# A change to a kernel

A Trainium2 kernel in Tile. Each change is traced through the code before it is run; then its result is given, and at the end why.

## The inputs

From the reference program:

~~~python
D_MODEL = 1024
BATCH = 1
SEQ = 512
DEPTH = 2
DEC_BATCH = 8
DEC_SEQ = 4
PAST_LEN = 4096
PAGE_SIZE = 128
N_BRANCH = 4
MIX_W = D_MODEL // N_BRANCH
POOL_WINDOWS = (2, 4, 8, 16)
POOL_GROUPS = len(POOL_WINDOWS)
POOL_GW = MIX_W // POOL_GROUPS
POOL_PAST = max(POOL_WINDOWS) - 1
RET_HEADS = 4
RET_DK = MIX_W // RET_HEADS
RET_DV = MIX_W // RET_HEADS
RET_CHUNK = 128
ROPE_BASE = 10000.0
SC_WIDTH = 3
RWKV_HEADS = 4
RWKV_HD = MIX_W // RWKV_HEADS
LORA_W = 64
LORA_A = 64
LORA_G = 128
RWKV_COLS = 3 * MIX_W + LORA_W + LORA_A + LORA_G
D_FF = 2816
FFN_WIDTH = 3
NORM_EPS = 1e-6
GN_EPS = 1e-6
RWKV_LN_EPS = 64e-5
L2_EPS = 1e-12
COL_POOL = 0
COL_RET = COL_POOL + MIX_W
COL_SC = COL_RET + 4 * MIX_W
COL_RWKV = COL_SC + 3 * MIX_W
COL_GATE = COL_RWKV + RWKV_COLS
IN_COLS = COL_GATE + N_BRANCH * D_MODEL
kernel_name = 'hybrid_pool_ret_sconv_rwkv7_step'
~~~

The reference program's inputs, by name, type and shape:

~~~text
x_prompt: float32 [1, 512, 1024]
x_sample: float32 [8, 4, 1024]
c_prompt: float32 [1, 1024]
c_sample: float32 [8, 1024]
state_pool: float32 [2, 8, 15, 256]
state_ret: float32 [2, 8, 4, 64, 64]
state_sconv: float32 [2, 8, 2, 256]
state_shift: float32 [2, 8, 1024]
state_wkv: float32 [2, 8, 4, 64, 64]
state_ffn: float32 [2, 8, 2, 5632]
w_ada: float32 [2, 1024, 6144]
b_ada: float32 [2, 6144]
norm1_g: float32 [2, 1024]
norm2_g: float32 [2, 1024]
w_in: float32 [2, 1024, 7168]
pool_w: float32 [2, 4, 64, 64]
pool_scale: float32 [2, 256]
sc_w: float32 [2, 3, 256]
rw_mu: float32 [2, 1024]
rw_w0: float32 [2, 256]
rw_w_lora: float32 [2, 64, 256]
rw_a0: float32 [2, 256]
rw_a_lora: float32 [2, 64, 256]
rw_g_lora: float32 [2, 128, 256]
rw_k_k: float32 [2, 256]
rw_k_a: float32 [2, 256]
rw_r_k: float32 [2, 4, 64]
rw_ln_g: float32 [2, 256]
rw_ln_b: float32 [2, 256]
w_br: float32 [2, 4, 256, 1024]
w_out: float32 [2, 1024, 1024]
w_up: float32 [2, 1024, 5632]
ffn_w: float32 [2, 3, 5632]
w_down: float32 [2, 2816, 1024]
final_g: float32 [1024]
~~~

## The kernel

This version passes the check below. Parts that the changes do not touch are left out, as marked.

~~~python
import math
from contextlib import ExitStack
import numpy as np
import concourse.bass as bass
import concourse.tile as tile
from concourse import mybir
from concourse._compat import with_exitstack
F32 = mybir.dt.float32
F32R = mybir.dt.float32r
AF = mybir.ActivationFunctionType
ALU = mybir.AluOpType
MUL, ADD, SUB, MAX = ALU.mult, ALU.add, ALU.subtract, ALU.max
D = 1024
SEQ = 512
NB = 8
DT = 4
TOK = SEQ + NB * DT
HALF = TOK // 2
# ... lines 19 to 21 left out
D_G, D_S, D_P = 12, 12, 18
# ... lines 23 to 28 left out
C_IDENT, C_ONES, C_BONES, C_TRI, C_TRS, C_MSK, C_MSS, C_RETM, C_RETS, C_MST, C_BM, C_INVC, C_INVW, C_G512, C_G4, C_STK = (
    0, 128, 256, 416, 544, 576, 640, 704, 832, 864, 896, 904, 934, 936, 938, 384)
NCST = 940
P_G1, P_G2, P_BADA, P_PSC, P_SCW, P_MU, P_A0, P_KK, P_KA, P_RK, P_LNG, P_LNB, P_FFW, P_FG = (
    0, 8, 16, 64, 66, 72, 80, 82, 84, 86, 88, 90, 92, 224)
NPAR = 232
@with_exitstack
def tile_hybrid_step(ctx: ExitStack, tc: tile.TileContext, io: dict):
    nc = tc.nc
    V, S, G, PE = nc.vector, nc.scalar, nc.gpsimd, nc.tensor
    L = io["wst"].shape[0]
    cnt = [0]
    def nm(s):
        cnt[0] += 1
# ... lines 43 to 49 stand in the diff
    psd = ctx.enter_context(tc.tile_pool(name="psd", bufs=3, space=bass.MemoryType.PSUM))
    psm = ctx.enter_context(tc.tile_pool(name="psm", bufs=5, space=bass.MemoryType.PSUM))
    def T4(dt=F32, w=(4, TOK)):
        return t4p.tile([128, *w], dt, tag="t4", name=nm("t4"))
    def ZR(n=562, dt=F32):
        return zrp.tile([128, n], dt, tag="zr", name=nm("zr"))
    def PM():
        return psm.tile([128, 512], F32, tag="m", name=nm("pm"))
    def PD():
        return psd.tile([128, 512], F32, tag="d", name=nm("pd"))
# ... lines 60 to 62 left out
    S.dma_start(sc, io["ct"])
    cst = base.tile([128, NCST], F32, name="cst")
    S.dma_start(cst[:, 0:C_TRI], io["cst"][:, 0:C_TRI])
    ident = cst[:, C_IDENT:C_IDENT + 128]
# ... lines 67 to 73 stand in the diff
    EPS6, EPSL, ZERO = eps[:, 3:4], eps[:, 1:2], eps[:, 2:3]
    pars = []
    for l in range(L):
        pars.append(parp.tile([128, NPAR], F32, tag="par", name=nm("par")))
    S.dma_start(pars[0], io["par"][0])
    wloaded = {}
    extra_pools = {}
    def load_unit(l, u):
        raw = wp.tile([128, 1024], F32, tag="raw", name=nm("raw"), bufs=3)
        nc.sync.dma_start(raw, io["wst"][l, u])
        dst = extra_pools.get((l, u))
        if dst is None:
            hi = wp.tile([128, 1024], F32R, tag="whi", name=nm("whi"))
            lo = wp.tile([128, 1024], F32R, tag="wlo", name=nm("wlo"))
        else:
            hi, lo = dst()
        S.copy(hi, raw)
        (G if (l, u) in ((0, 1), (0, 2)) else V).tensor_tensor(out=lo, in0=raw, in1=hi, op=SUB)
# ... lines 92 to 101 left out
    def mm3(ps, w, s, x, first, last):
# ... lines 103 to 105 left out
        PE.matmul(ps, lhsT=a, rhs=xh, start=first, stop=False)
        PE.matmul(ps, lhsT=a, rhs=xl, start=False, stop=False)
        PE.matmul(ps, lhsT=b, rhs=xh, start=False, stop=last)
        nmm[0] += 3
# ... lines 110 to 129 stand in the diff
            step(e)
    HS = [(0, HALF), (HALF, TOK)]
    def unit(w, s0, xs, half):
        ps = PD()
        c0, c1 = HS[half]
        n = len(xs)
        for k, (xh, xl) in enumerate(xs):
            mm3(ps[:, :HALF], w, s0 + k, (xh[:, c0:c1], xl[:, c0:c1]), k == 0, k == n - 1)
        return ps
    sgc = ZR(256)
    S.activation(sgc, sc.rearrange("p k j -> p (k j)"), AF.Sigmoid)
    V.tensor_tensor(out=sc.rearrange("p k j -> p (k j)"), in0=sc.rearrange("p k j -> p (k j)"), in1=sgc, op=MUL)
    mods = [parp.tile([128, 48, 9], F32, tag="mod", name=nm("mod")) for _ in range(L)]
    scl = [parp.tile([128, 2, 8, 9], F32, tag="scl", name=nm("scl")) for _ in range(L)]
    def scales(l, secs, ks):
        m = mods[l].rearrange("p (s k) j -> p s k j", k=8)
        for i, (q, pg) in enumerate(((1, P_G1), (4, P_G2))):
# ... lines 147 to 151 left out
        ps = PM()
# ... lines 153 to 172 left out
        ps = PM()
# ... lines 174 to 195 left out
    def ada_load(l, sec, ns):
        def f(k):
            if ns == 1:
                t = wp.tile([128, 1024], F32, tag="raw", name=nm("raw"), bufs=3)
            else:
                t = T4(w=(2176,))[:, 0:2048]
# ... lines 202 to 204 left out
    def ada_all(l, secs, ns):
        for q in secs[::ns]:
            yield from ada(l, q, ns, ada_load(l, q, ns))
    def xk(xt, k):
        return xt[k // 4][:, k % 4, :]
    def sum_sq(acc, x):
        sq = ZR(x.shape[1])
        S.activation(sq, x, AF.Square)
        if acc is None:
# ... lines 214 to 241 stand in the diff
        S.activation(u[:, :npc], u[:, :npc], AF.Identity, bias=shA[:, k, 0:1], scale=sA[:, k, 0:1])
        if half == 1:
            us = smp(u[:, npc:HALF])
            V.tensor_tensor(out=us, in0=us, in1=sA[:, k, 1:9].unsqueeze(2).broadcast_to([128, NB, DT]), op=MUL)
            V.tensor_tensor(out=us, in0=us, in1=shA[:, k, 1:9].unsqueeze(2).broadcast_to([128, NB, DT]), op=ADD)
# ... lines 247 to 266 stand in the diff
    def both_halves(run, norm):
        ng = None
        for half in range(2):
            acc = None
            for m in range(8):
                acc = sum_sq(acc, run(m, half))
            if ng:
                finish(ng)
            ng = spawn(norm(half, acc), 24)
        return ng
    def new_hh():
        return [T4(F32R) for _ in range(4)]
    def ops_of(hh):
        return [(hh[k // 4][:, k % 4, :], hh[2 + k // 4][:, k % 4, :]) for k in range(8)]
    def residual(xt, m, ps, half, gate):
        c0, c1 = HS[half]
        npc = HALF if half == 0 else SEQ - HALF
        x = xk(xt, m)
        V.scalar_tensor_tensor(out=x[:, c0:c0 + npc], in0=ps[:, :npc], scalar=gate[:, m, 0:1], in1=x[:, c0:c0 + npc],
                               op0=MUL, op1=ADD)
        if half == 1:
            t = ZR(32)
            V.tensor_tensor(out=smp(t), in0=smp(ps[:, npc:HALF]),
                            in1=gate[:, m, 1:9].unsqueeze(2).broadcast_to([128, NB, DT]), op=MUL)
            V.tensor_tensor(out=x[:, SEQ:TOK], in0=x[:, SEQ:TOK], in1=t, op=ADD)
        return x[:, c0:c1]
    def par_rows(par):
# ... lines 294 to 299 stand in the diff
            PE.matmul(ps[:, :HALF], lhsT=bones, rhs=src_halves[:, c0:c1], start=True, stop=True)
            if floor is not None:
                V.tensor_scalar(out=out[:, c0:c1], in0=ps[:, :HALF], scalar1=floor, scalar2=None, op0=MAX)
                S.activation(out[:, c0:c1], out[:, c0:c1], AF.Ln, bias=ZERO)
            else:
                S.activation(out[:, c0:c1], ps[:, :HALF], AF.Ln, bias=bias, scale=scale)
    def exp_half(out):
        S.activation(out[:, 0:TOK], out[:, 0:TOK], AF.Exp, scale=-0.5)
    def split_hilo(src, hi, lo):
        S.copy(hi, src)
        V.tensor_tensor(out=lo, in0=src, in1=hi, op=SUB)
    def rwkv(l, za, zb, M, yD):
        par = pars[l]
        kkb = T4()
        lora = M["lora"]
        sgt = T4(w=(2176,))
# ... lines 316 to 341 left out
        rss = []
        for p in range(2):
            rs = ZR(TOK)
            ln_bones(sqs[p], TOK, None, None, rs, floor=1e-24)
            rss.append(rs)
        for p, rs in enumerate(rss):
# ... lines 348 to 358 left out
        LG = [T4(w=(17, 2, 64)) for _ in range(2)]
        BK = T4(w=(17, 2, 64))
        dec = M["dec"]
        def products(T):
            n = 128 if T < 4 else 32
            nch = n // 32
            st = 32 if T < 4 else DT
            t0 = T * 128
            psc = PM()
            for p in range(2):
                rhs = cst[:, C_TRI:C_TRI + 128] if T < 4 else cst[0:32, C_TRS:C_TRS + 32]
                PE.matmul(psc[:, n * p:n * (p + 1)], lhsT=sig[0:n, T, 128 * p:128 * p + 128], rhs=rhs, start=True, stop=True)
            pv = psc[:, 0:2 * n]
            e1 = ZR(512)
            E = e1[:, 0:2 * n].rearrange("p (q x) -> p q x", q=2)
            Ei = e1[:, 256:256 + 2 * n].rearrange("p (q x) -> p q x", q=2)
            S.activation(e1[:, 0:2 * n], pv, AF.Exp)
            S.activation(e1[:, 256:256 + 2 * n], pv, AF.Exp, scale=-1.0)
            G.tensor_copy(dec[:, :, 4 * T:4 * T + n // st], E[:, :, st - 1::st])
            for q in range(2):
                r = par_rows(q)
                o = LG[q][r, 4 * T:4 * T + nch, :, :]
# ... lines 381 to 398 stand in the diff
            bkv = bkn
            if T < 4:
                bkn = products(T + 1)
            psA = PM()
            psB = PM()
            for c in range(nch):
                for p in range(2):
                    cc = (c * 2 + p) * 64
                    for q in range(2):
                        r = par_rows(q)
                        PE.matmul(psB[kv_rows(q), cc:cc + 64], lhsT=bkv[r, p, c].rearrange("r w t -> r (w t)"),
                                  rhs=ident[r, 64 * q:64 * q + 64], start=True, stop=True)
            for c in range(nch):
                for p in range(2):
                    cc = (c * 2 + p) * 64
                    for q in range(2):
                        r = par_rows(q)
                        PE.matmul(psA[kv_rows(q), cc:cc + 64], lhsT=bkv[r, p, c].rearrange("r w t -> r (w t)"),
                                  rhs=LG[q][r, 4 * T + c, p, :], start=True, stop=True)
            S.copy(BK[:, 4 * T:4 * T + nch, :, :].rearrange("r c p t -> r (c p t)"), psB[:, 0:nch * 128])
            mc = C_MSK if T < 4 else C_MSS
            for q in range(2):
                r = kv_rows(q)
                V.tensor_tensor(
                    out=LG[q][r, 4 * T:4 * T + nch, :, :].rearrange("r c p t -> r (c p) t"),
                    in0=psA[r, 0:nch * 128].rearrange("r (x t) -> r x t", t=64),
                    in1=cst[r, mc:mc + 64].unsqueeze(1).broadcast_to([64, 2 * nch, 64]), op=MUL)
# ... lines 426 to 437 stand in the diff
            V.tensor_tensor(out=rk, in0=zb[:, p, :], in1=za[:, 2 + p, :], op=MUL)
            rks.append(rk)
        yield 20
        psA2 = PM()
# ... lines 442 to 449 stand in the diff
                ps = PM()
# ... lines 451 to 464 stand in the diff
        X = zaf[:, 1024:1536].rearrange("p (s t) -> p s t", t=32)
        tm = zaf[:, 1536:2048].rearrange("p (s t) -> p s t", t=32)
        nc.sync.dma_start(Nb[0:64], scr1)
        nc.sync.dma_start(Nb[64:128], scr1)
# ... lines 469 to 492 stand in the diff
            V.tensor_tensor(out=tm[:, 0:nq, 0:m], in0=X[:, 0:nq, s:s + 1].broadcast_to([128, nq, m]),
                            in1=Nb[:, s:s + 1, s + 1:32].broadcast_to([128, nq, m]), op=MUL)
            V.tensor_tensor(out=X[:, 0:nq, s + 1:32], in0=X[:, 0:nq, s + 1:32], in1=tm[:, 0:nq, 0:m], op=ADD)
        for s in range(31):
            substitute(s)
            if s % 2:
# ... lines 499 to 549 stand in the diff
        P0 = None
        g0s = None
        yield 42
        for ch in range(16):
            T, c = ch // 4, ch % 4
            if c == 0:
# ... lines 556 to 577 stand in the diff
                    r = kv_rows(q)
                    PE.matmul(psP[par_rows(q), 64 * p:64 * p + 64], lhsT=BK[r, ch, p, :], rhs=Z[q][r, c % 2, p, :],
# ... lines 580 to 586 stand in the diff
            Pt = M["pool"].tile([128, 2, 64], F32, tag="pt", name=nm("pt"), bufs=2)
            if Pn is None:
                V.tensor_copy(Pt, pP)
            else:
                V.tensor_tensor(out=Pt, in0=pP, in1=Pn, op=ADD)
            Pn = M["pool"].tile([128, 2, 64], F32, tag="pn", name=nm("pn"), bufs=2)
            if ch < 15:
                Zt, cn = (Z, 1) if c % 2 == 0 else (Zn, 0)
                for q in range(2):
                    r = par_rows(q)
                    V.tensor_tensor(out=Zt[q][r, cn], in0=Pt[r], in1=db[r], op=MUL)
            G.tensor_tensor(out=Pn, in0=Pt, in1=db, op=MUL)
            if c == 3:
                S.copy(yv[:, :, T * 128:T * 128 + 128], pY)
            if c % 2:
                Z = Zn
            if ch == 14:
                psG0 = PM()
                g0v = psG0[:, 0:128].rearrange("r (p w b t) -> r p w b t", p=2, w=2, t=DT)
                for p in range(2):
                    for b in range(NB):
                        for q in range(2):
                            r = par_rows(q)
                            PE.matmul(g0v[r, p, :, b, :], lhsT=P0[p][r, 64 * b:64 * b + 64],
                                      rhs=LG[q][r, 16, p, :].rearrange("r (w b t) -> r w b t", w=2, t=DT)[:, :, b, :],
                                      start=True, stop=True)
                g0 = ZR(128)
                S.copy(g0, psG0[:, 0:128])
                g0s = g0.rearrange("r (p w x) -> r p w x", p=2, w=2)
            yield D_P
        G.dma_start(io["o_wkv_p"][l], Pn)
# ... lines 618 to 633 stand in the diff
            for q in range(2):
                r = kv_rows(q)
                V.tensor_tensor(out=Zx[r].rearrange("r (b i) -> r b i", b=NB),
# ... lines 637 to 654 stand in the diff
            G.tensor_tensor(out=pb, in0=pb, in1=dec[:, p, 16:24].unsqueeze(2).broadcast_to([128, NB, 64]), op=MUL)
            G.dma_start(io["o_wkv_s"][l, :, p], P0[p])
        M["scan_done"] = True
        yield 12
        rss = [ZR(TOK) for _ in range(2)]
        for p in range(2):
            y = yv[:, p, :]
            for c0, c1 in HS:
                ps = PM()
                PE.matmul(ps[:, :HALF], lhsT=bones, rhs=y[:, c0:c1], start=True, stop=True)
                V.scalar_tensor_tensor(out=y[:, c0:c1], in0=ps[:, :HALF], scalar=-1.0 / 64, in1=y[:, c0:c1], op0=MUL, op1=ADD)
            S.activation(rss[p], y, AF.Square)
        yield 30
        for rs in rss:
            ln_bones(rs, TOK, 1.0 / 64, EPSL, rs)
        for rs in rss:
            exp_half(rs)
# ... lines 672 to 682 left out
    def retention(l, p, rt, M, yB):
        vk = T4(w=(2176,))
        vt = vk[:, 0:512].rearrange("j (T e) -> j T e", T=4)
# ... lines 686 to 688 left out
        S0 = ZR(512)
        G.dma_start(S0, io["s_ret"][l, :, p])
        for src, dst in ((2, vt), (1, kt)):
            ps = PM()
            for T in range(4):
                PE.transpose(ps[:, 128 * T:128 * T + 128], rt[:, src, 128 * T:128 * T + 128], ident)
            S.copy(dst.rearrange("j T e -> j (T e)"), ps)
        sms = []
        pss = [PM(), PM()]
        for T in range(4):
            for q in range(2):
                r = par_rows(q)
                PE.matmul(pss[q][:, 128 * T:128 * T + 128], lhsT=rt[r, 1, 128 * T:128 * T + 128],
                          rhs=rt[r, 0, 128 * T:128 * T + 128], start=True, stop=True)
        for ps in pss:
            sm = ZR(512)
# ... lines 705 to 711 stand in the diff
            r = par_rows(q)
            PE.matmul(ps[32 * q:32 * q + 32, 0:32], lhsT=rt[r, 1, SEQ:TOK], rhs=rt[r, 0, SEQ:TOK], start=True, stop=True)
        for i, src in enumerate((2, 1)):
            for q in range(2):
                r = par_rows(q)
                PE.matmul(pv[32 * q:32 * q + 32, 64 * i:64 * i + 64], lhsT=rt[r, src, SEQ:TOK], rhs=ident[r, 64 * q:64 * q + 64],
                          start=True, stop=True)
        pst = PM()
        for T in range(4):
            for q in range(2):
                PE.matmul(pst[par_rows(q), 64 * T:64 * T + 64], lhsT=kt[:, T, par_rows(q)], rhs=vt[:, T, par_rows(q)],
                          start=True, stop=True)
        sms_s = ZR(32)
        V.tensor_tensor(out=sms_s[0:64], in0=ps[0:64, 0:32], in1=cst[0:64, C_RETS:C_RETS + 32], op=MUL)
        vks = ZR(128)
        S.copy(vks[0:64], pv[0:64, 0:128])
        V.tensor_copy(Sb[:, 1], pst[:, 0:64])
        for T in range(1, 4):
            V.tensor_tensor(out=Sb[:, T + 1], in0=pst[:, 64 * T:64 * T + 64], in1=Sb[:, T], op=ADD)
        S.activation(Sb[:, 0], Sb[:, 4], AF.Copy, scale=cst[:, C_G512 + p:C_G512 + p + 1])
        G.dma_start(io["o_ret_p"][l, :, p], Sb[:, 0])
        Vx = ZR(512)
# ... lines 734 to 740 stand in the diff
                r = par_rows(q)
                PE.matmul(psO[r, 128 * T:128 * T + 128], lhsT=vt[:, T, r], rhs=sms[q][:, 128 * T:128 * T + 128],
                          start=(T == 0), stop=(T == 0), skip_group_check=True)
        for T in range(1, 4):
            for q in range(2):
                r = par_rows(q)
                PE.matmul(psO[r, 128 * T:128 * T + 128], lhsT=Sb[r, T, :], rhs=rt[r, 0, 128 * T:128 * T + 128],
                          start=False, stop=True, skip_group_check=True)
        psC = PM()
        psO2 = PM()
        for b in range(NB):
            for q in range(2):
                r = par_rows(q)
                PE.matmul(psC[r, 4 * b:4 * b + 4], lhsT=S0[r, 64 * b:64 * b + 64], rhs=rt[r, 0, SEQ + 4 * b:SEQ + 4 * b + 4],
                          start=True, stop=True)
        for q in range(2):
            r = par_rows(q)
            PE.matmul(psO2[r, 0:32], lhsT=vks[32 * q:32 * q + 32, 0:64], rhs=sms_s[32 * q:32 * q + 32, :], start=True, stop=True)
        psX = PM()
        for q in range(2):
            rr = slice(32 * q, 32 * q + 32)
            PE.matmul(psX[par_rows(q), :], lhsT=vks[rr, 64:128], rhs=Vx[rr], start=True, stop=True)
        S.copy(o[:, 0:SEQ], psO)
        S.copy(o[:, SEQ:TOK], psC[:, 0:32])
        V.tensor_tensor(out=o[:, SEQ:TOK], in0=psO2[:, 0:32], in1=o[:, SEQ:TOK], op=ADD)
        sq = ZR(TOK)
        S.activation(sq, o, AF.Square)
        V.tensor_tensor(out=S0, in0=psX, in1=S0, op=ADD)
        S.activation(S0, S0, AF.Copy, scale=cst[:, C_G4 + p:C_G4 + p + 1])
        G.dma_start(io["o_ret_s"][l, :, p], S0)
        yield 24
        rs = ZR(TOK)
        ln_bones(sq, TOK, 1.0 / 64, EPS6, rs)
        exp_half(rs)
        V.tensor_tensor(out=o, in0=o, in1=rs, op=MUL)
        V.tensor_tensor(out=o, in0=o, in1=rt[:, 3, :], op=MUL)
        if p == 0:
            yB.append(T4(F32R))
        split_hilo(o, yB[0][:, 2 * p, :], yB[0][:, 2 * p + 1, :])
# ... lines 780 to 790 stand in the diff
            fn(dst[:, pad:pad + HALF], ps[:, :HALF], slice(0, HALF))
        else:
            n = SEQ - HALF
            fn(dst[:, pad + HALF:pad + SEQ], ps[:, :n], slice(HALF, SEQ))
            d = dst[:, pad + SEQ:pad + SEQ + NB * (pad + DT)].rearrange("p (b t) -> p b t", b=NB)
            fn(d[:, :, pad:pad + DT], smp(ps[:, n:HALF]), None)
    def first_units(k):
        xh, xl = hh[k // 4][:, k % 4, :], hh[2 + k // 4][:, k % 4, :]
        for half in range(2):
            c0, c1 = HS[half]
# ... lines 801 to 803 left out
    xt = [T4(), T4()]
    for i in range(4):
        nc.sync.dma_start(xt[i // 2][:, 2 * (i % 2):2 * (i % 2) + 2], io["xT"][:, 2 * i:2 * i + 2])
    raws = []
    def raw_first(k):
        raws.append(T4(w=(2176,)))
# ... lines 810 to 813 left out
    sbs = T4(w=(2176,))
    for k in range(3, 4):
        raw_first(k)
    acc = None
# ... lines 818 to 828 stand in the diff
        if k + 4 < 8:
            raw_first(k + 4)
        if k:
            next(afs[k])
        if k >= 2:
            first_units(k - 2)
        next(afs[k])
        for half in range(2):
            x = xk(xt, k)[:, HS[half][0]:HS[half][1]]
            V.tensor_tensor(out=x, in0=x, in1=rss[half], op=MUL)
            modulate(x, k, half, scl[0][:, 0], mods[0][:, 0:8, :], hh)
    nc.sync.dma_start(cst[:, C_TRI:NCST], io["cst"][:, C_TRI:NCST])
    for k in range(6, 8):
        first_units(k)
    for l in range(1, L):
        nc.sync.dma_start(pars[l], io["par"][l])
    xsrc = io["xT"]
    for l in range(L):
        par = pars[l]
        mod = mods[l]
        mctx = ExitStack()
        mp = mctx.enter_context(tc.tile_pool(name=f"mix{l}", bufs=1, reuse_waits="tile"))
        M = {"pool": mp}
        ld = nc.sync if l == 0 else G
        M["lora"] = mp.tile([128, 768], F32, name=nm("lora"))
# ... lines 854 to 862 stand in the diff
        M["rkb"] = mp.tile([128, 2, 128], F32, name=nm("rkb"))
        M["nkk"] = mp.tile([128, 2], F32, name=nm("nkk"))
        G.tensor_scalar(out=M["nkk"], in0=par[:, P_KK:P_KK + 2], scalar1=-1.0, scalar2=None, op0=MUL)
        omm = mp.tile([128, 8], F32, name=nm("omm"))
        spo = mp.tile([128, 2, NB, 15], F32, name=nm("spo"))
        ld.dma_start(spo, io["s_pool"][l])
        ssc = mp.tile([128, 2, NB, 2], F32, name=nm("ssc"))
        ld.dma_start(ssc, io["s_sc"][l])
        ssh = mp.tile([128, 8, NB], F32, name=nm("ssh"))
        ld.dma_start(ssh, io["s_shift"][l])
        osh = mp.tile([128, 8, 9], F32, name=nm("osh"))
        osc = mp.tile([128, 2, 9, 2], F32, name=nm("osc"))
        opo = mp.tile([128, 2, 9, 15], F32, name=nm("opo"))
        G.tensor_scalar(out=M["oma"], in0=par[:, P_KA:P_KA + 2], scalar1=-1.0, scalar2=1.0, op0=MUL, op1=ADD)
        G.tensor_scalar(out=omm, in0=par[:, P_MU:P_MU + 8], scalar1=-1.0, scalar2=1.0, op0=MUL, op1=ADD)
        for p in range(2):
            G.tensor_scalar(out=M["rkb"][:, p, :], in0=bones, scalar1=par[:, P_RK + p:P_RK + p + 1], scalar2=None, op0=MUL)
        hops = ops_of(hh)
        za, zb = T4(), T4()
# ... lines 882 to 906 left out
        else:
            ws = [getw(l, u) for u in range(4)]
            for half in range(2):
                for i in range(4):
                    evac_rw(i, unit(ws[i], 0, hops, half), half)
                finish(ng)
# ... lines 913 to 915 left out
            for half in range(2):
                evac_rw(i, unit(w, 0, hops, half), half)
        ui = 8
# ... lines 919 to 925 stand in the diff
            cv = ZR(560)
            S.activation(cv, u[:, 0:560], AF.Copy, scale=wcol(0))
            V.scalar_tensor_tensor(out=cv, in0=u[:, 1:561], scalar=wcol(1), in1=cv, op0=MUL, op1=ADD)
            V.scalar_tensor_tensor(out=cv, in0=u[:, 2:562], scalar=wcol(2), in1=cv, op0=MUL, op1=ADD)
            return cv
        for j, uid in enumerate(SC_UNITS):
# ... lines 932 to 934 left out
            for half in range(2):
                c0, c1 = HS[half]
                ps = unit(w, 0, hops, half)
                if kind == "C":
                    if half == 0:
                        scs["C"] = ZR(TOK)
                    S.copy(scs["C"][:, c0:c1], ps[:, :HALF])
                elif kind == "h":
# ... lines 943 to 971 left out
        acc = []
        mix = None
        def gates(ys, first, last, hooks=()):
# ... lines 975 to 977 left out
            def project(m, wb, gss):
# ... lines 979 to 983 left out
                for half in range(2):
                    c0, c1 = HS[half]
                    gs = gss[half]
# ... lines 987 to 995 left out
            for m in range(8):
# ... lines 997 to 1002 left out
                for half in range(2):
                    ps = unit(w, 0, hops, half)
                    gs = ZR(HALF)
# ... lines 1006 to 1061 left out
        for j, uid in enumerate(RET_UNITS):
# ... lines 1063 to 1067 left out
            rt = rts[p]
# ... lines 1069 to 1073 left out
            for half in range(2):
                c0, c1 = HS[half]
                ps = unit(w, 0, hops, half)
                if kind < 2:
                    S.copy(qn[:, c0:c1], ps[:, :HALF])
                elif kind == 2:
                    S.copy(rt[:, 2, c0:c1], ps[:, :HALF])
                else:
                    sg = ZR(HALF)
                    S.activation(sg, ps[:, :HALF], AF.Sigmoid)
                    V.tensor_tensor(out=rt[:, 3, c0:c1], in0=ps[:, :HALF], in1=sg, op=MUL)
            if kind < 2:
                for blk in range(4):
                    S.dma_start(qs[32 * blk:32 * blk + 32, :], qn[32 * (blk ^ 1):32 * (blk ^ 1) + 32, :])
                V.tensor_tensor(out=qn, in0=qn, in1=tb[0], op=MUL)
                G.tensor_tensor(out=qs, in0=qs, in1=tb[1], op=MUL)
                V.tensor_tensor(out=rt[:, kind, :], in0=qn, in1=qs, op=ADD)
            if kind == 3:
# ... lines 1092 to 1097 stand in the diff
        def extra(i):
            def f():
                if i < 2:
                    return (wop.tile([128, 1024], F32R, name=nm("woh")), wop.tile([128, 1024], F32R, name=nm("wol")))
                t = T4(F32R, w=(2176,))
# ... lines 1103 to 1106 left out
        xt = [T4(), T4()]
        for i in range(2):
            nc.sync.dma_start(xt[i], xsrc[:, 4 * i:4 * i + 4])
# ... lines 1110 to 1121 left out
        fp = fctx.enter_context(tc.tile_pool(name=f"ffn{l}", bufs=1, reuse_waits="tile"))
# ... lines 1123 to 1215 left out
        else:
            finish(both_halves(down(3), lambda half, acc: norm_final(xt, half, acc)))
        fctx.close()
def _constants():
# ... lines 1220 to 1222 left out
    c[:, C_IDENT:C_IDENT + 128] = np.eye(128)
# ... lines 1224 to 1229 left out
    c[:32, C_TRS:C_TRS + 32] = KAPPA * (same4 & (j[:, None] <= j[None, :]))
    c[:, C_MSK:C_MSK + 32] = r[:, None] < j[None, :]
    c[:, C_MSK + 32:C_MSK + 64] = r[:, None] <= j[None, :]
# ... lines 1233 to 1238 stand in the diff
    c[:, C_BM:C_BM + 8] = (r[:, None] // 4 == np.arange(8)[None, :])
    w = np.array([[2, 8], [4, 16]])[i // 64]
    for p in range(2):
        c[:, C_INVC + 15 * p:C_INVC + 15 * p + 15] = 1.0 / np.minimum(w[:, p:p + 1], np.arange(15)[None, :] + 1)
# ... lines 1243 to 1245 left out
    for p in range(2):
        hp = 2 * p + i // 64
        c[:, C_G512 + p] = np.exp(lg[hp] * SEQ)
        c[:, C_G4 + p] = np.exp(lg[hp] * DT)
    c[:, C_STK:C_STK + 32] = r[:, None] == np.arange(32)[None, :]
# ... lines 1251 to 1259 left out
    cosv, sinv = np.cos(ang), np.sin(ang)
# ... lines 1261 to 1296 left out
        out.append(_units(tu[[x for j in range(a, b) for x in (j, 22 + j)]]))
# ... lines 1298 to 1363 left out
def _unpack(r, L):
# ... lines 1365 to 1375 left out
    return (c(y[:SEQ].reshape(1, SEQ, D)), c(y[SEQ:].reshape(NB, DT, D)),
            c(pool[:, :1]), c(ret_p), c(scv[:, :1]), c(sh[:, :1]), c(wkv_p), c(ffn[:, :1]),
            c(pool[:, 1:]), c(ret_s), c(scv[:, 1:]), c(sh[:, 1:]), c(wkv_s), c(ffn[:, 1:]))
def kernel(**inputs):
    import concourse.bacc as bacc
    from concourse.bass_utils import run_bass_kernel_spmd
# ... lines 1382 to 1388 stand in the diff
        io[name] = nc.dram_tensor(f"in_{name}", v.shape, mybir.dt.from_np(v.dtype), kind="ExternalInput").ap()
    outs = _outs(L)
    for name, shape in outs.items():
# ... lines 1392 to 1397 left out
~~~

## The check

Each version is built for the chip and then run in the instruction-level simulator with its race detector on. The run must end, and the outputs must be finite and agree with the reference within bounds. A version can fail by a data race, a semaphore race, a deadlock, NaN or inf, wrong values, a read of memory that it has not written, or a refusal by the build. The simulator fills memory that was never written with NaN and refuses most reads of bytes that still belong to an earlier tile. Tile gives a tile its slot at its first write; tiles of one tag take their slots in the order in which the code first writes them, while other ready work may be reordered; a deadlock over slots is found when the kernel is built.

## Change 1, to the kernel above

~~~diff
--- before.py
+++ after.py
@@ -43,7 +43,7 @@
         return f"{s}_{cnt[0]}"
     base = ctx.enter_context(tc.tile_pool(name="base", bufs=1))
     parp = ctx.enter_context(tc.tile_pool(name="parp", bufs=2))
-    t4p = ctx.enter_context(tc.tile_pool(name="t4p", bufs=13))
+    t4p = ctx.enter_context(tc.tile_pool(name="t4p", bufs=14))
     zrp = ctx.enter_context(tc.tile_pool(name="zrp", bufs=10))
     wp = ctx.enter_context(tc.tile_pool(name="wp", bufs=4))
     drp = ctx.enter_context(tc.tile_pool(name="drp", bufs=2, space=bass.MemoryType.DRAM))
@@ -67,7 +67,6 @@
     ones = cst[:, C_ONES:C_ONES + 128]
     bones = cst[:, C_BONES:C_BONES + 128]
     eps = base.tile([128, 4], F32, name="eps")
-    V.memset(eps[:, 0:1], 1e-6 * 2.0 ** -20)
     V.memset(eps[:, 3:4], 1e-6)
     V.memset(eps[:, 1:2], 64e-5)
     V.memset(eps[:, 2:3], 0.0)
@@ -110,20 +109,25 @@
         slot()
     nmm, gens = [0], []
     def spawn(g, after=0, slack=0):
-        e = {"due": nmm[0] + abs(after), "pe": after >= 0, "g": g, "slack": slack}
+        e = {"due": nmm[0] + abs(after), "pe": after >= 0, "g": g, "slack": slack, "tile": False}
         gens.append(e)
         return e
     def step(e):
         d = next(e["g"], None)
         if d is None:
             gens.remove(e)
-        else:
-            e["due"], e["pe"] = nmm[0] + abs(d), d >= 0
+            return
+        d, e["tile"] = d if isinstance(d, tuple) else (d, False)
+        e["due"], e["pe"] = nmm[0] + abs(d), d >= 0
     def slot():
         for e in [e for e in gens if not e["pe"] and nmm[0] >= e["due"]]:
             step(e)
-        if any(e["pe"] and nmm[0] >= e["due"] + e["slack"] for e in gens):
-            for e in [e for e in gens if e["pe"] and nmm[0] >= e["due"]]:
+        due = [e for e in gens if e["pe"] and nmm[0] >= e["due"]]
+        urgent = [e for e in due if not e["slack"]]
+        tiled = any(e["tile"] for e in urgent)
+        for e in due:
+            late = nmm[0] - e["due"]
+            if tiled or late >= (1 if urgent else 4) * e["slack"]:
                 step(e)
     def finish(e):
         while e in gens:
@@ -214,28 +218,16 @@
             return sq
         V.tensor_tensor(out=acc, in0=acc, in1=sq, op=ADD)
         return acc
-    def rstd_of(accs, out):
-        n = HALF // 4
-        pm = PM()
-        rt = ZR(400)
-        m = 4 * len(accs)
-        for i in range(m):
-            PE.matmul(pm[0:n, i:i + 1], lhsT=accs[i // 4][:, n * (i % 4):n * (i % 4) + n], rhs=ones[:, 0:1], start=True, stop=True)
-        r = rt[0:n, 300:300 + m]
-        S.activation(r, pm[0:n, 0:m], AF.Sqrt, bias=eps[0:n, 0:1], scale=2.0 ** -20)
-        V.reciprocal(r, r)
-        ds = []
-        for h in range(len(accs)):
-            d = rt if h == 0 else ZR(HALF)
-            V.tensor_tensor(out=d[0:n, 0:HALF].rearrange("p (i t) -> p i t", i=4),
-                            in0=ident[0:n, 0:n].unsqueeze(1).broadcast_to([n, 4, n]),
-                            in1=r[:, 4 * h:4 * h + 4].unsqueeze(2).broadcast_to([n, 4, n]), op=MUL)
-            ds.append(d)
-        yield 18
-        for d in ds:
+    def rstd_of(accs):
+        out = []
+        for acc in accs:
             ps = PM()
-            PE.matmul(ps[:, 0:HALF], lhsT=ones[0:n, :], rhs=d[0:n, 0:HALF], start=True, stop=True)
-            out.append(ps[:, 0:HALF])
+            PE.matmul(ps[:, 0:HALF], lhsT=ones, rhs=acc, start=True, stop=True)
+            rs = ZR(HALF)
+            S.activation(rs, ps[:, 0:HALF], AF.Sqrt, bias=EPS6)
+            V.reciprocal(rs, rs)
+            out.append(rs)
+        return out
     def modulate(u, k, half, sA, shA, hh):
         c0, c1 = HS[half]
         npc = HALF if half == 0 else SEQ - HALF
@@ -247,20 +239,18 @@
         split_hilo(u, hh[k // 4][:, k % 4, c0:c1], hh[2 + k // 4][:, k % 4, c0:c1])
     def norm_half(xt, half, acc, sA, shA, hh):
         c0, c1 = HS[half]
-        rs = []
-        yield from rstd_of([acc], rs)
+        rs = rstd_of([acc])[0]
         for k in range(8):
             u = ZR(HALF)
-            V.tensor_tensor(out=u, in0=xk(xt, k)[:, c0:c1], in1=rs[0], op=MUL)
+            V.tensor_tensor(out=u, in0=xk(xt, k)[:, c0:c1], in1=rs, op=MUL)
             modulate(u, k, half, sA, shA, hh)
             yield -6
     def norm_final(xt, half, acc):
         c0, c1 = HS[half]
-        rs = []
-        yield from rstd_of([acc], rs)
+        rs = rstd_of([acc])[0]
         for k in range(8):
             x = xk(xt, k)[:, c0:c1]
-            V.scalar_tensor_tensor(out=x, in0=x, scalar=pars[0][:, P_FG + k:P_FG + k + 1], in1=rs[0], op0=MUL, op1=MUL)
+            V.scalar_tensor_tensor(out=x, in0=x, scalar=pars[0][:, P_FG + k:P_FG + k + 1], in1=rs, op0=MUL, op1=MUL)
             if k % 2:
                 nc.sync.dma_start(io["o_y"][:, k - 1:k + 1, c0:c1], xt[k // 4][:, k % 4 - 1:k % 4 + 1, c0:c1])
             yield -6
@@ -294,6 +284,16 @@
         return slice(64 * par, 64 * par + 64)
     def kv_rows(par):
         return slice(64, 128) if par == 0 else slice(0, 64)
+    def b_rows(q, p):
+        return slice(64 * (1 - q) + 32 * p, 64 * (1 - q) + 32 * p + 32)
+    def k_rows(q, p):
+        return b_rows(q, 1 - p)
+    def a_cols(q):
+        return slice(32 * q, 32 * q + 32)
+    def r_cols(q):
+        return a_cols(1 - q)
+    def g_rows(q, p):
+        return slice(64 * p + 32 * q, 64 * p + 32 * q + 32)
     def ln_bones(src_halves, n, scale, bias, out, floor=None):
         for c0, c1 in HS:
             ps = PM()
@@ -381,18 +381,20 @@
                 ot = o.rearrange("r c p t -> r p c t")
                 kb = kkb[r, 0:2, t0:t0 + n].rearrange("r p (c t) -> r p c t", t=32)
                 Er = E[r].rearrange("r p (c t) -> r p c t", t=32)
-                V.tensor_tensor(out=ot[:, :, :, 1:32], in0=kb[:, :, :, 1:32], in1=Er[:, :, :, 0:31], op=MUL)
-                G.tensor_copy(ot[:, :, :, 0:32:st], kb[:, :, :, 0:32:st])
-                V.tensor_tensor(out=ot[:, :, :, 32:64], in0=zb[r, 0:2, t0:t0 + n].rearrange("r p (c t) -> r p c t", t=32),
+                oa, orr = ot[:, :, :, a_cols(q)], ot[:, :, :, r_cols(q)]
+                V.tensor_tensor(out=oa[:, :, :, 1:32], in0=kb[:, :, :, 1:32], in1=Er[:, :, :, 0:31], op=MUL)
+                G.tensor_copy(oa[:, :, :, 0:32:st], kb[:, :, :, 0:32:st])
+                V.tensor_tensor(out=orr, in0=zb[r, 0:2, t0:t0 + n].rearrange("r p (c t) -> r p c t", t=32),
                                 in1=Er, op=MUL)
             bks = ZR(512)
             bkv = bks[:, 0:4 * n].rearrange("p (q c w t) -> p q c w t", q=2, w=2, t=32)
             for w, src in enumerate((kkb, za)):
-                V.tensor_tensor(out=bkv[:, :, :, w, :], in0=src[:, 2:4, t0:t0 + n].rearrange("p q (c t) -> p q c t", t=32),
-                                in1=Ei.rearrange("p q (c t) -> p q c t", t=32), op=MUL)
+                for p in range(2):
+                    V.tensor_tensor(out=bkv[:, p, :, w ^ p, :], in0=src[:, 2 + p, t0:t0 + n].rearrange("p (c t) -> p c t", t=32),
+                                    in1=Ei[:, p, :].rearrange("p (c t) -> p c t", t=32), op=MUL)
             return bkv
         bkn = products(0)
-        yield 48
+        yield 48, True
         for T in range(5):
             n = 128 if T < 4 else 32
             nch = n // 32
@@ -426,12 +428,11 @@
             if T == 3:
                 scr1 = drp.tile([64, 32, 32], F32, tag="scr1", name=nm("scr1"))
                 for q in range(2):
-                    r0 = 64 if q == 0 else 0
                     for p in range(2):
                         nc.sync.dma_start(scr1[(2 * q + p) * 16:(2 * q + p) * 16 + 16].rearrange("c s t -> s c t"),
-                                          LG[q][r0:r0 + 32, 0:16, p, 0:32])
+                                          LG[q][b_rows(q, p), 0:16, p, a_cols(q)])
             if T < 4:
-                yield 44
+                yield 44, True
         rks = []
         for p in range(2):
             rk = ZR(TOK)
@@ -442,8 +443,7 @@
         for p in range(2):
             for q in range(2):
                 r = par_rows(q)
-                r0 = 64 if q == 0 else 0
-                PE.matmul(psA2[r0:r0 + 32, 32 * p:32 * p + 32], lhsT=LG[q][r, 16, p, 0:32], rhs=bkv[r, p, 0, 0, :],
+                PE.matmul(psA2[b_rows(q, p), 0:32], lhsT=LG[q][r, 16, p, a_cols(q)], rhs=bkv[r, p, 0, p, :],
                           start=True, stop=True)
         for p in range(2):
             for c0, c1 in HS:
@@ -451,14 +451,9 @@
                 PE.matmul(ps[:, :HALF], lhsT=lora[:, 512 + 128 * p:640 + 128 * p], rhs=za[:, 1, c0:c1], start=True, stop=True)
                 S.copy(kkb[:, p, c0:c1], ps[:, :HALF])
         An, IA, I2 = M["sinv"]
-        for q in range(2):
-            r0 = 64 if q == 0 else 0
-            rr = slice(r0, r0 + 32)
-            V.tensor_tensor(out=An[rr].rearrange("r (p t) -> r p t", p=2), in0=psA2[rr, 0:64].rearrange("r (p t) -> r p t", p=2),
-                            in1=cst[rr, C_MST:C_MST + 32].unsqueeze(1).broadcast_to([32, 2, 32]), op=MUL)
-            idb = ident[rr, r0:r0 + 32].unsqueeze(1).broadcast_to([32, 2, 32])
-            V.tensor_tensor(out=IA[rr].rearrange("r (p t) -> r p t", p=2), in0=An[rr].rearrange("r (p t) -> r p t", p=2),
-                            in1=idb, op=ADD)
+        eye = cst[:, C_STK:C_STK + 32]
+        V.tensor_tensor(out=An, in0=psA2[:, 0:32], in1=cst[:, C_MST:C_MST + 32], op=MUL)
+        V.tensor_tensor(out=IA, in0=An, in1=eye, op=ADD)
         scr2 = drp.tile([64, 16, 2, 32], F32, tag="scr2", name=nm("scr2"))
         zaf = za.rearrange("p a b -> p (a b)")
         Nb = zaf[:, 0:1024].rearrange("p (s t) -> p s t", t=32)
@@ -469,24 +464,16 @@
         nc.sync.dma_start(X, io["xinit"])
         yield 24
         psN = PM()
-        XTs = M["xts"]
         for q in range(2):
-            r0 = 64 if q == 0 else 0
-            rr = slice(r0, r0 + 32)
             for p in range(2):
-                PE.matmul(psN[rr, 32 * p:32 * p + 32], lhsT=An[rr, 32 * p:32 * p + 32], rhs=LG[q][rr, 16, p, 0:32],
-                          start=True, stop=True)
+                rr = b_rows(q, p)
+                PE.matmul(psN[rr, 0:32], lhsT=An[rr], rhs=LG[q][rr, 16, p, a_cols(q)], start=True, stop=True)
         for p in range(2):
             for c0, c1 in HS:
                 ps = PM()
                 PE.matmul(ps[:, :HALF], lhsT=M["rkb"][:, p, :], rhs=rks[p][:, c0:c1], start=True, stop=True)
                 V.tensor_tensor(out=kkb[:, 2 + p, c0:c1], in0=ps[:, :HALF], in1=zb[:, 2 + p, c0:c1], op=MUL)
-        for q in range(2):
-            r0 = 64 if q == 0 else 0
-            rr = slice(r0, r0 + 32)
-            idb = ident[rr, r0:r0 + 32].unsqueeze(1).broadcast_to([32, 2, 32])
-            V.tensor_tensor(out=I2[rr].rearrange("r (p t) -> r p t", p=2), in0=psN[rr, 0:64].rearrange("r (p t) -> r p t", p=2),
-                            in1=idb, op=ADD)
+        V.tensor_tensor(out=I2, in0=psN[:, 0:32], in1=eye, op=ADD)
         yield -24
         def substitute(s):
             nq, m = s // 2 + 1, 31 - s
@@ -499,51 +486,56 @@
                 yield -14
         for h in range(2):
             nc.sync.dma_start(scr2[:, :, h, :], X[64 * h:64 * h + 64])
-        XT = M["xt"]
+        XT = T4(w=(17, 128))
+        G.memset(XT, 0.0)
         for q in range(2):
             for p in range(2):
                 nc.sync.dma_start(
-                    XT[32 * q:32 * q + 32, :, p, :],
+                    XT[g_rows(q, p), 0:16, b_rows(q, p)],
                     scr2[(2 * q + p) * 16:(2 * q + p) * 16 + 16].rearrange("c s h t -> (s h) c t"))
-        yield 36
-        def newZ(c0, nch):
+        yield 48
+        def values(t0):
+            psV = PM()
+            for p in range(2):
+                PE.transpose(psV[:, 128 * p:128 * p + 128], zb[:, 2 + p, t0:t0 + 128], ident)
+            vT = M["pool"].tile([128, 2, 2, 64], F32, tag="vt", name=nm("vt"), bufs=2)
+            S.copy(vT.rearrange("r p q i -> r (p q i)"), psV[:, 0:256])
+            return vT
+        def newZ(blocks):
             Z = [M["pool"].tile([128, 2, 2, 64], F32, tag=f"z{q}", name=nm("z"), bufs=2) for q in range(2)]
-            G.memset(Z[0][64:96], 0.0)
-            G.memset(Z[1][0:32], 0.0)
-            psV = PM()
-            for c in range(nch):
+            for q in range(2):
                 for p in range(2):
-                    cc = (c * 2 + p) * 64
-                    for q in range(2):
-                        r0 = 96 if q == 0 else 32
-                        r = par_rows(q)
-                        t0 = 32 * (c0 + c)
-                        PE.matmul(psV[r0:r0 + 32, cc:cc + 64], lhsT=zb[r, 2 + p, t0:t0 + 32], rhs=ident[r, 64 * q:64 * q + 64],
-                                  start=True, stop=True)
-            for q in range(2):
-                r0 = 96 if q == 0 else 32
-                S.copy(Z[q][r0:r0 + 32, 0:nch].rearrange("r c p i -> r (c p i)"), psV[r0:r0 + 32, 0:nch * 128])
+                    G.memset(Z[q][b_rows(q, p), :, p, :], 0.0)
+                    for c, (vT, j) in enumerate(blocks):
+                        V.tensor_copy(Z[q][k_rows(q, p), c, p, :], vT[32 * j:32 * j + 32, p, q, :])
             return Z
-        def sa_of(xt, gs):
+        def g_out(psG):
+            gs = M["pool"].tile([128, 64], F32, tag="gs", name=nm("gs"), bufs=2)
+            for q in range(2):
+                for p in range(2):
+                    r = g_rows(q, p)
+                    (V.tensor_copy if q else S.copy)(gs[r], psG[r, 128 * q + 64 * p:128 * q + 64 * p + 64])
+            return gs
+        def sa_of(ch, gs, Zc):
             psS = PM()
-            for p in range(2):
-                for q in range(2):
-                    r0 = 64 if q == 0 else 0
-                    PE.matmul(psS[r0:r0 + 32, 64 * p:64 * p + 64], lhsT=xt(q, p), rhs=gs[32 * q:32 * q + 32, p, :],
-                              start=True, stop=True)
-            return psS
-        def sa_out(psS, Zc):
-            V.tensor_copy(Zc[0][64:96], psS[64:96, 0:128].rearrange("r (p i) -> r p i", p=2))
-            S.copy(Zc[1][0:32], psS[0:32, 0:128].rearrange("r (p i) -> r p i", p=2))
+            PE.matmul(psS[:, 0:64], lhsT=XT[:, ch, :], rhs=gs, start=True, stop=True)
+            for q in range(2):
+                for p in range(2):
+                    r = b_rows(q, p)
+                    (V.tensor_copy if q else S.copy)(Zc[q][r, p, :], psS[r, 0:64])
+        def cols(x):
+            return x.rearrange("r p t -> r (p t)")
         yv = zb[:, 0:2, :]
         psX = PM()
         for p in range(2):
             for q in range(2):
-                r0 = 64 if q == 0 else 0
-                PE.matmul(psX[32 * q:32 * q + 32, 32 * p:32 * p + 32], lhsT=IA[r0:r0 + 32, 32 * p:32 * p + 32],
-                          rhs=I2[r0:r0 + 32, 32 * p:32 * p + 32], start=True, stop=True)
-        V.tensor_copy(XTs[0:64].rearrange("r p t -> r (p t)"), psX[0:64, 0:64])
-        Z = newZ(0, 2)
+                rr = b_rows(q, p)
+                PE.matmul(psX[g_rows(q, p), 0:32], lhsT=IA[rr], rhs=I2[rr], start=True, stop=True)
+        for p in range(2):
+            for q in range(2):
+                V.tensor_copy(XT[g_rows(q, p), 16, b_rows(q, p)], psX[g_rows(q, p), 0:32])
+        vT = values(0)
+        Z = newZ([(vT, 0), (vT, 1)])
         for q in range(2):
             G.memset(Z[q][par_rows(q), 0], 0.0)
         Pn = None
@@ -556,22 +548,23 @@
                 psY = PM()
                 pY = psY[:, 0:256].rearrange("p (q x) -> p q x", q=2)
             psG = PM()
-            for p in range(2):
-                for q in range(2):
-                    PE.matmul(psG[32 * q:32 * q + 32, 64 * p:64 * p + 64], lhsT=LG[q][:, ch, p, 0:32],
-                              rhs=Z[q][:, c % 2, p, :], start=True, stop=True)
-            gs = M["pool"].tile([64, 2, 64], F32, tag="gs", name=nm("gs"), bufs=2)
-            S.copy(gs.rearrange("r p i -> r (p i)"), psG[0:64, 0:128])
+            for q in range(2):
+                PE.matmul(psG[:, 128 * q:128 * q + 128], lhsT=cols(LG[q][:, ch]), rhs=cols(Z[q][:, c % 2]), start=True, stop=True)
+            gs = g_out(psG)
             if ch == 13:
                 P0 = [ZR(512) for _ in range(2)]
                 for p in range(2):
                     G.dma_start(P0[p], io["s_wkv"][l, :, p])
             yield D_G
-            psS = sa_of(lambda q, p: XT[32 * q:32 * q + 32, ch, p, :], gs)
-            if c % 2 == 0:
-                Zn = newZ(ch + 2, 2 if ch < 14 else 1)
-            sa_out(psS, [Z[0][:, c % 2], Z[1][:, c % 2]])
-            yield D_S
+            sa_of(ch, gs, [Z[0][:, c % 2], Z[1][:, c % 2]])
+            if c == 1:
+                vT2 = values(128 * T + 128 if T < 3 else TOK - 128)
+            if c == 0:
+                Zn = newZ([(vT, 2), (vT, 3)])
+            elif c == 2:
+                vT = vT2
+                Zn = newZ([(vT, 0), (vT, 1)] if T < 3 else [(vT, 3)])
+            yield D_S, True
             psP = PM()
             for p in range(2):
                 for q in range(2):
@@ -580,7 +573,7 @@
                               start=True, stop=True)
             for p in range(2):
                 for q in range(2):
-                    PE.matmul(pY[par_rows(q), p, 32 * c:32 * c + 32], lhsT=Z[q][:, c % 2, p, :], rhs=LG[q][:, ch, p, 32:64],
+                    PE.matmul(pY[par_rows(q), p, 32 * c:32 * c + 32], lhsT=Z[q][:, c % 2, p, :], rhs=LG[q][:, ch, p, r_cols(q)],
                               start=True, stop=True)
             pP = psP[:, 0:128].rearrange("r (p i) -> r p i", p=2)
             db = dec[:, :, ch:ch + 1].broadcast_to([128, 2, 64])
@@ -618,16 +611,13 @@
         for q in range(2):
             G.memset(Z[q][par_rows(q), 0], 0.0)
         psG = PM()
-        for p in range(2):
-            for q in range(2):
-                o = psG[32 * q:32 * q + 32, 64 * p:64 * p + 64]
-                PE.matmul(o, lhsT=LG[q][:, 16, p, 0:32], rhs=Z[q][:, 0, p, :], start=True, stop=False)
-                PE.matmul(o, lhsT=g0s[:, p, 0, :], rhs=ident[:, 64 * q:64 * q + 64], start=False, stop=True)
-        gs = M["pool"].tile([64, 2, 64], F32, tag="gs", name=nm("gs"), bufs=2)
-        S.copy(gs.rearrange("r p i -> r (p i)"), psG[0:64, 0:128])
+        for q in range(2):
+            o = psG[:, 128 * q:128 * q + 128]
+            PE.matmul(o, lhsT=cols(LG[q][:, 16]), rhs=cols(Z[q][:, 0]), start=True, stop=False)
+            PE.matmul(o, lhsT=g0, rhs=ident[:, 64 * q:64 * q + 64].unsqueeze(1).broadcast_to([128, 2, 64]), start=False, stop=True)
+        gs = g_out(psG)
         yield D_G
-        psS = sa_of(lambda q, p: XTs[32 * q:32 * q + 32, p, :], gs)
-        sa_out(psS, [Z[0][:, 0], Z[1][:, 0]])
+        sa_of(16, gs, [Z[0][:, 0], Z[1][:, 0]])
         Zxs = []
         for p in range(2):
             Zx = ZR(512)
@@ -637,18 +627,20 @@
                                 in0=Z[q][r, 0, p, :].unsqueeze(1).broadcast_to([64, NB, 64]),
                                 in1=cst[r, C_BM:C_BM + 8].unsqueeze(2).broadcast_to([64, NB, 64]), op=MUL)
             Zxs.append(Zx)
-        yield 36
+        yield 36, True
         psY = PM()
         pY = psY[:, 0:64].rearrange("p (q x) -> p q x", q=2)
         for p in range(2):
             for q in range(2):
-                PE.matmul(pY[par_rows(q), p, :], lhsT=Z[q][:, 0, p, :], rhs=LG[q][:, 16, p, 32:64], start=True, stop=True)
+                PE.matmul(pY[par_rows(q), p, :], lhsT=Z[q][:, 0, p, :], rhs=LG[q][:, 16, p, r_cols(q)], start=True, stop=True)
         psXs = [PM(), PM()]
         for p in range(2):
             for q in range(2):
                 r = kv_rows(q)
                 PE.matmul(psXs[p][par_rows(q), :], lhsT=BK[r, 16, p, :], rhs=Zxs[p][r], start=True, stop=True)
-        V.tensor_tensor(out=yv[:, :, SEQ:TOK], in0=pY, in1=g0s[:, :, 1, :], op=ADD)
+        for q in range(2):
+            r = par_rows(q)
+            V.tensor_tensor(out=yv[r, :, SEQ:TOK], in0=pY[r], in1=g0s[r, :, 1 - q, :], op=ADD)
         for p in range(2):
             V.tensor_tensor(out=P0[p], in0=psXs[p], in1=P0[p], op=ADD)
             pb = P0[p].rearrange("r (b i) -> r b i", b=NB)
@@ -705,7 +697,7 @@
             V.tensor_tensor(out=sm.rearrange("j (T i) -> j T i", T=4), in0=ps.rearrange("j (T i) -> j T i", T=4),
                             in1=cst[:, C_RETM:C_RETM + 128].unsqueeze(1).broadcast_to([128, 4, 128]), op=MUL)
             sms.append(sm)
-        yield 24
+        yield 24, True
         ps = PM()
         pv = PM()
         for q in range(2):
@@ -734,7 +726,7 @@
         V.tensor_tensor(out=Vx[0:64].rearrange("r (b e) -> r b e", b=NB),
                         in0=vks[0:64, 0:64].unsqueeze(1).broadcast_to([64, NB, 64]),
                         in1=cst[0:64, C_BM:C_BM + 8].unsqueeze(2).broadcast_to([64, NB, 64]), op=MUL)
-        yield 24
+        yield 24, True
         psO = PM()
         for T in range(4):
             for q in range(2):
@@ -780,11 +772,11 @@
     def retentions(l, rts, M, yB):
         while not (M.get("ret0") and M.get("scan_done")):
             yield -6
-        yield 18
+        yield 18, True
         yield from retention(l, 0, rts[0], M, yB)
         while not M.get("ret1"):
             yield -6
-        yield 18
+        yield 18, True
         yield from retention(l, 1, rts[1], M, yB)
     def pad_evac(fn, dst, ps, half, pad):
         if half == 0:
@@ -818,11 +810,8 @@
     for k in range(8):
         acc = sum_sq(acc, xk(xt, k))
     afs = [ada_first(k) for k in range(8)]
-    rss = []
-    rg = rstd_of([acc[:, c0:c1] for c0, c1 in HS], rss)
-    next(rg)
+    rss = rstd_of([acc[:, c0:c1] for c0, c1 in HS])
     next(afs[0])
-    next(rg, None)
     hh = new_hh()
     ps0 = [[PD() for _ in range(3)], [PM() for _ in range(3)]]
     for k in range(8):
@@ -854,9 +843,7 @@
         ld.dma_start(M["lora"], io["lora"][l])
         pw = mp.tile([128, 2, 128], F32, name=nm("pw"))
         ld.dma_start(pw, io["poolw"][l])
-        M["xt"] = mp.tile([64, 16, 2, 32], F32, name=nm("xt"))
-        M["xts"] = mp.tile([64, 2, 32], F32, name=nm("xts"))
-        sinv = mp.tile([128, 3, 64], F32, name=nm("sinv"))
+        sinv = mp.tile([128, 3, 32], F32, name=nm("sinv"))
         M["sinv"] = [sinv[:, i] for i in range(3)]
         M["dec"] = mp.tile([128, 2, 24], F32, name=nm("dec"))
         M["oma"] = mp.tile([128, 2], F32, name=nm("oma"))
@@ -919,7 +906,7 @@
         yD, yB = [], []
         rw = spawn(rwkv(l, za, zb, M, yD), -3)
         if l == 0:
-            spawn(ada_all(0, range(2, 6), 1), -30, 900)
+            ada0 = spawn(ada_all(0, range(2, 6), 1), -30, 60)
         yC = T4(F32R)
         scs = {}
         def conv3(u, wcol):
@@ -1092,6 +1079,8 @@
                 M[f"ret{p}"] = True
         gates(lambda: yD[0], False, False, [lambda: None, lambda: finish(rw)])
         gates(lambda: yB[0], False, True, [lambda: None, lambda: finish(rets)])
+        if l == 0:
+            finish(ada0)
         mctx.close()
         wctx = ExitStack()
         wop = wctx.enter_context(tc.tile_pool(name=f"wo{l}", bufs=1, reuse_waits="tile"))
@@ -1233,6 +1222,8 @@
     s4 = (r[:, None] // 4 == j[None, :] // 4)
     c[:, C_MSS:C_MSS + 32] = s4 & (r[:, None] < j[None, :])
     c[:, C_MSS + 32:C_MSS + 64] = s4 & (r[:, None] <= j[None, :])
+    for o in (C_MSK, C_MSS):
+        c[0:64, o:o + 64] = np.roll(c[0:64, o:o + 64], 32, axis=1)
     c[:, C_RETM:C_RETM + 128] = i[:, None] <= i[None, :]
     c[:, C_RETS:C_RETS + 32] = s4 & (r[:, None] <= j[None, :])
     c[:, C_MST:C_MST + 32] = s4 & (r[:, None] > j[None, :])
@@ -1382,7 +1373,7 @@
     a = {k: np.asarray(v) for k, v in inputs.items()}
     L = a["w_in"].shape[0]
     arrays = _pack(a)
-    nc = bacc.Bacc("TRN2", target_bir_lowering=False, num_devices=1)
+    nc = bacc.Bacc("TRN2", target_bir_lowering=False, num_devices=1, dynamic_dma_scratch_size=8192)
     io, feed = {}, {}
     for name, v in arrays.items():
         feed[f"in_{name}"] = np.ascontiguousarray(v)
~~~

### Trace

1. Hunks in order.
- `t4p` goes 13→14; one eps memset is dropped.
- `spawn`/`step`/`slot` get a tile flag and a lateness rule.
- `rstd_of` becomes a plain function returning ZR tiles; `norm_half`, `norm_final` and the start-up follow.
- New helpers `b_rows`, `k_rows`, `a_cols`, `r_cols`, `g_rows`.
- LG columns and bkv `w` slots are permuted; scr1, psA2, An, IA, I2 and psN follow.
- XT becomes a T4 `[128,17,128]`; `values`, `newZ`, `g_out` and `sa_of` are rewritten, with tag `vt` new.
- The chunk scan, the sample step and yv follow; some yields become tuples.
- `xt`/`xts` go and sinv shrinks. ada0 is kept and finished. Masks are rolled. The DMA scratch becomes 8192.

2. Scale of the norm. Does dropping `2.0 ** -20` leave it right? The old form took the reciprocal of sqrt((s+1e-6)·2^-20), which is 1024/sqrt(s+1e-6), and multiplied through `ones`. That gives rstd only if `ones` holds 1/1024, so s is already the mean. The new `AF.Sqrt, bias=EPS6` then `V.reciprocal` gives 1/sqrt(mean+1e-6). EPS6 is `eps[:, 3:4]`, still set to 1e-6. Column 0 has no printed reader left. Operands: ones [128,128], acc [128,272], output 272 columns of one bank.

3. Lifetime of `rs`. It is now a ZR tile held for eight steps, where the broadcast formerly sat in PSUM. At start-up two are held; in `both_halves` acc, sq, rs, u and t make about five of ten slots. Some FFN lines are left out, so that total cannot be formed there. No printed cycle.

4. Scheduler. `step` unpacks `d if isinstance(d, tuple) else (d, False)`, so `yield 48, True` and `yield -6` both work. A generator that ends is removed and returns before the unpacking. `due` is a fresh list, so removal is safe. With slack 0, late >= 0 always steps. `finish(ada0)` precedes `mctx.close()` and the later residuals; earlier completion only helps.

5. Space. T4 is 2176·4 = 8704 B, so 14 take 121856. zrp takes 22720 with its slots padded to 32 B. wp takes 12288+16384+16384 = 45056. parp takes 2·(928+1728+576) = 6464. cst, eps and the 256-column sc add about 4832. The sum is about 200928. With 224 KiB less 8 KiB, 221184 B, about 20.2 KB remain; formerly about 20.7 KB remained. The mix pool is lora 3072, pw 1024, rkb 1024, spo 960, opo 1080, the other small tiles near 1.5 KB, pt/pn 2048, z 4096, vt 2048, gs 512: about 17.3 KB, which fits. wop's four 4096 B tiles also fit. The FFN pool's lines are left out and it loses about 512 B; undecided there. The Trainium skill (SBUF) ties that 16 KiB to the SWDGE descriptor carveout; the printed GpSimd DMAs move long rows per partition, so halving it shows no overflow.

6. Block order of bkv. Slot `w ^ p`: for p=0, b is at 0 and k at 1; for p=1, b is at 1 and k at 0. So psA and psB rows put b at 64(1−q)+32p, which is `b_rows(q, p)`, and k at `k_rows`. psA2 takes `bkv[r, p, 0, p, :]`: b of p sits in slot 0^p = p. Agrees.

7. Columns and masks. LG[0] has a at 0:32, r at 32:64; LG[1] the reverse. Masked rows for q=0 are 64:128 (unrolled, strict part first); for q=1 they are 0:64, rolled by 32, so the strict part is at 32:64. Both agree with `a_cols`. The roll runs after both C_MSS writes and covers C_MSK too.

8. Sample inverse. psA2 is written in quadrants 64, 96 (q=0) and 0, 32 (q=1), so `V.tensor_tensor(out=An, in0=psA2[:, 0:32]...)` reads only written rows. `eye` is C_STK, 384:416, inside the first DMA (0:416), and holds r == column. psN uses An[rr] and LG[q][rr,16,p,a_cols(q)] on the same rows, including 96:128. Is a start of 96 legal? The tensor-engine page lists 0/32/64/96. The outputs of different row tiles stay in different quadrants of the bank, so no collision as the PSUM page states it.

9. XT. `G.memset(XT, 0.0)` covers all 17·128 columns; the DMAs then fill `g_rows(q, p), 0:16, b_rows(q, p)` with 32×16×32, matching "(s h) c t". Index 16 comes from psX, whose four quadrants g_rows = 64p+32q are all written. XT holds one T4 slot until chunk 16, and one slot was added.

10. Trip ch=0. `cols(LG[q][:, 0])` is [128,128]; output row 64p+col, column 128q+64p'+i. The wanted block is rows 64p+32q, columns 128q+64p: exactly `g_out`'s slice. Is all of Z written? b_rows are zeroed, k_rows copied from vT, par_rows memset at index 0. Cross-p products are finite and ignored. S and V read different quadrants of psG. gs gets all four quadrants. `sa_of`: XT maps g_rows(q,p) to b_rows(q,p), and Zc receives those rows.

11. vT rotation. T=0: chunks 0,1 come from values(0). c=0 takes (vT,2),(vT,3); c=1 makes values(128); c=2 switches and takes 0,1. At T=3, c=1 takes 416:544, and c=2 takes block 3, tokens 512:544. Two vt buffers suffice, since the old vT's last read is at c=0. The copy shifts partitions by whole 32-row quadrants; the input and output have separate start partitions, and it has one tensor input.

12. Chunk state. For even c, Z index 1 gets par_rows from Pt; for odd c, Zn index 0. Zn is made at c=0 and c=2, as needed. At ch=14 the single-chunk Zn has index 0 only; ch=15 uses Z index 1, and chunk 16 uses Zn index 0, memset before psG.

13. Sample step. g0 is [128,128] in (p,w,x); its output row 64p+32w+x carries a where w=q, matching g_rows. The broadcast ident gives column 64p'+i for both p'. Group q=0 closes before q=1's start clears the bank's bits. yv reads `g0s[r, :, 1 - q, :]`: w=1 for q=0 and w=0 for q=1, both r. The 3-D moving operand against a 2-D output has equal counts, 128; whether the builder objects is not printed.

14. PSUM slots. Per chunk: psY, psG, psS, then psV, psP, each evacuated before the next except psY. Five suffice, and psS is now emptied before psV.

15. Weighing. No printed line shows a fault. The riskiest new access is the full-width psG product over Z, closed by newZ's memset of b_rows, its copies into k_rows and the writes of par_rows. The remaining doubts are the unseen FFN space and the broadcast operand. A pass is expected.

Verdict before the run: it passes the check (chance of passing: 79 in 100).

### Result

The version passed the check. It also gave the right result on a Trainium2 chip.

## Why change 1 passed

A near version read memory that it had not written, or went out of bounds:

~~~text
RuntimeError: Attempt to read data for sbuf tensor scl_6_96 (id: 14) accessed memory that's uninitialized
~~~

From that version to this one:

~~~diff
--- before.py
+++ after.py
@@ -124,7 +124,9 @@
             step(e)
         due = [e for e in gens if e["pe"] and nmm[0] >= e["due"]]
-        tiled = any(e["tile"] and not e["slack"] for e in due)
+        urgent = [e for e in due if not e["slack"]]
+        tiled = any(e["tile"] for e in urgent)
         for e in due:
-            if tiled or nmm[0] >= e["due"] + e["slack"]:
+            late = nmm[0] - e["due"]
+            if tiled or late >= (1 if urgent else 4) * e["slack"]:
                 step(e)
     def finish(e):
@@ -905,5 +907,5 @@
         rw = spawn(rwkv(l, za, zb, M, yD), -3)
         if l == 0:
-            spawn(ada_all(0, range(2, 6), 1), -30, 900)
+            ada0 = spawn(ada_all(0, range(2, 6), 1), -30, 60)
         yC = T4(F32R)
         scs = {}
@@ -1078,4 +1080,6 @@
         gates(lambda: yD[0], False, False, [lambda: None, lambda: finish(rw)])
         gates(lambda: yB[0], False, True, [lambda: None, lambda: finish(rets)])
+        if l == 0:
+            finish(ada0)
         mctx.close()
         wctx = ExitStack()
~~~

The place most likely to break is the background generator `ada_all(0, range(2, 6), 1)`, which fills layer 0's later modulation sections. Counting the printed `nm` calls (two `par`, one `zr`, two `mod`, then `scl`) makes `scl_6` layer 0's `scl`, so the near run read that tile before the generator had written all of it; likely the second norm's scale (section 4), since the reading lines are left out.

Before change 1, `slot` stepped every due generator with `pe` set, ada included, whenever one such slack-0 generator was due (ada's own yields are left out; that its later steps have `pe` set follows only from its being given a slack). That pull protected the unguarded `spawn(..., 900)`. The near version made such a step of ada only when a due slack-0 generator had its `tile` flag set, or when ada was 900 matmuls late, and kept no handle with which to finish it.

The passing version shortens the wait to 60 (240 when nothing urgent is due) and adds `finish(ada0)` before `mctx.close()`, ahead of the layer's residual and second norm. The finish is the guarantee; the shorter wait can only leave it less to do. Which of the three hunks alone suffices is not run.

The deciding rule comes from the code and the message: a generator emits its writes only when stepped, so a read coded earlier finds unwritten memory.

The other rewrites (blocks, masks, XT) hold as traced; the chip result agrees.

The trace in hindsight. Step 4 holds the line of the guarantee, "`finish(ada0)` precedes `mctx.close()`", but never asks what the new lateness rule does to ada's pace; "earlier completion only helps" treats that guard as a bonus. Step 15 names the psG product as riskiest instead.

Step 14 is false in "Per chunk: psY, psG, psS, then psV, psP": psY is made at `c == 0` and psV at `c == 1`, once per four chunks. The rest recounts, including the sum of about 200928 B and the 17.3 KB pool.

Step 2's value of `ones` is an inference; step 3's "about five of ten" is a guess, and steps 3 and 5 meet left-out FFN lines. The result settles the FFN space and the broadcast moving operand.

To carry over. When a change alters how interleaved generators are stepped, check for each one that writes tiles read later that a `finish` stands before the first reader, rather than relying on the pace at which other generators pull it along.
